# A change to a kernel

A Trainium2 kernel in Tile. Each change is traced through the code before it is run; then its result is given, and at the end why.

## The inputs

From the reference program:

~~~python
D_MODEL = 2048
BATCH = 1
SEQ = 512
DEPTH = 2
N_META = 16
GRID_W = 64
EPS = 1e-5
N_EVEN = (DEPTH + 1) // 2
N_ODD = DEPTH // 2
SSD_HEAD_DIM = 64
SSD_WIDTH = D_MODEL
SSD_HEADS = SSD_WIDTH // SSD_HEAD_DIM
SSD_GROUPS = 8
SSD_STATE = 128
SSD_GN = SSD_GROUPS * SSD_STATE
SSD_CONV = 5
SSD_CONV_CH = SSD_WIDTH + 2 * SSD_GN
CHUNK = 128
CONV_WIDTH = D_MODEL
CONV_KERNEL = 31
IN_E_SIZES = (SSD_WIDTH,
              SSD_WIDTH,
              SSD_GN,
              SSD_GN,
              SSD_HEADS,
              SSD_HEADS,
              CONV_WIDTH,
              CONV_WIDTH,
              CONV_WIDTH)
IN_E = sum(IN_E_SIZES)
OUT_E = SSD_WIDTH + CONV_WIDTH
NA_HEAD_DIM = 64
NA_WIDTH = D_MODEL
NA_HEADS = NA_WIDTH // NA_HEAD_DIM
NA_KH = 8
NA_KW = 16
IN_O = 4 * NA_WIDTH
kernel_name = "hybrid_ssd_conformer_natten_encoder"
_drawn_inputs = setup_inputs
def setup_inputs(seed: int = 0) -> dict:
    key = jax.random.key(seed)
    ks = jax.random.split(key, 24)
    f32 = jnp.float32
    ne, no = N_EVEN, N_ODD
    def nrm(k, shape, scale):
        return jax.random.normal(k, shape, f32) * scale
    dt0 = jnp.exp(jax.random.uniform(ks[6], (ne, 2, SSD_HEADS), f32, math.log(1e-3), math.log(1e-1)))
    return {
        "x": nrm(ks[0], (BATCH, SEQ, D_MODEL), 1.0),
        "meta_tokens": nrm(ks[1], (N_META, D_MODEL), 1.0),
        "e_norm_g": 1.0 + nrm(ks[2], (ne, D_MODEL), 0.02),
        "e_w_in": nrm(ks[3], (ne, D_MODEL, IN_E), D_MODEL ** -0.5),
        "e_conv_w": nrm(ks[4], (ne, SSD_CONV, SSD_CONV_CH), SSD_CONV ** -0.5),
        "e_conv_b": nrm(ks[5], (ne, SSD_CONV_CH), 0.02),
        "e_dt_bias": dt0 + jnp.log(-jnp.expm1(-dt0)),
        "e_A_log": jnp.log(jax.random.uniform(ks[7], (ne, 2, SSD_HEADS), f32, 1.0, 16.0)),
        "e_D": 1.0 + nrm(ks[8], (ne, SSD_HEADS), 0.1),
        "e_ssd_norm_g": 1.0 + nrm(ks[9], (ne, SSD_WIDTH), 0.02),
        "e_dw_w": nrm(ks[10], (ne, CONV_KERNEL, CONV_WIDTH), CONV_KERNEL ** -0.5),
        "e_dw_b": nrm(ks[11], (ne, CONV_WIDTH), 0.02),
        "e_ln_g": 1.0 + nrm(ks[12], (ne, CONV_WIDTH), 0.02),
        "e_ln_b": nrm(ks[13], (ne, CONV_WIDTH), 0.02),
        "e_w_out": nrm(ks[14], (ne, OUT_E, D_MODEL), OUT_E ** -0.5),
        "o_norm_g": 1.0 + nrm(ks[15], (no, D_MODEL), 0.02),
        "o_w_in": nrm(ks[16], (no, D_MODEL, IN_O), D_MODEL ** -0.5),
        "o_rpb": nrm(ks[17], (no, NA_HEADS, 2 * NA_KH - 1, 2 * NA_KW - 1), 0.1),
        "o_w_out": nrm(ks[18], (no, NA_WIDTH, D_MODEL), NA_WIDTH ** -0.5),
        "final_norm_g": 1.0 + nrm(ks[19], (D_MODEL,), 0.02),
    }
def setup_inputs(seed=0):
    import zlib
    import numpy as np
    out = dict(_drawn_inputs(seed))
    spreads = {}
    factors = {'e_norm_g': 3.063,
     'e_conv_b': 2.984,
     'e_ssd_norm_g': 4.989,
     'e_dw_b': 7.484,
     'e_ln_g': 8.0,
     'e_ln_b': 8.0,
     'o_norm_g': 8.0,
     'o_rpb': 8.0,
     'final_norm_g': 24.731,
     'e_D': 27.845}
    for name, (base, spread) in spreads.items():
        noise = np.random.default_rng([zlib.crc32(name.encode()), seed]).standard_normal(out[name].shape)
        drawn = base * np.exp(spread * noise) if base else spread * noise
        out[name] = __import__('jax').numpy.asarray(drawn.astype(out[name].dtype))
    for name, factor in factors.items():
        out[name] = (out[name] * factor).astype(out[name].dtype)
    return out
~~~

## The kernel

This version passes the check below. Parts that the changes do not touch are left out, as marked.

~~~python
from collections import deque
from contextlib import ExitStack
import numpy as np
import concourse.bacc as bacc
import concourse.bass as bass
import concourse.tile as tile
from concourse import mybir
from concourse._compat import with_exitstack
from concourse.bass_utils import run_bass_kernel_spmd
F32 = mybir.dt.float32
F32R = mybir.dt.float32r
AF = mybir.ActivationFunctionType
ALU = mybir.AluOpType
P = 128
D = 2048
KT = D // P
KH = KT // 2
NM = 16
S = 512
L = NM + S
HL = L // 2
GW = 64
# ... lines 23 to 26 left out
HD = 64
CH = 88
NC = L // CH
NH = 32
KC = 31
KW = 16
# ... lines 33 to 35 left out
RUN = 7 * 31 + 32 + 16
SOFF = tuple(16 * w - WIN0[w] + 7 * 31 + 31 for w in range(NWIN))
NK = GR * WC + NM
WIN = ((0, 208, ((0, 0, 8), (80, 8, 16)), 64), (64, NK, ((16, 0, WC),), 0), (208, NK, ((0, 0, WC),), 256), (336, 208, ((0, 8, 16), (144, 24, 8)), 128))
# ... lines 40 to 42 left out
for _n, _w in (("eg", 16), ("cw", 160), ("cb", 32), ("sg", 16), ("dw", 16 * KC), ("db", 16),
               ("lg", 16), ("lb", 16), ("og", 16), ("fg", 16), ("dd", 16), ("dtb", 1), ("al", 1)):
    PAR[_n] = (_o, _o + _w)
    _o += _w
NPAR = _o
SB_, CB_ = 7000, 6000
ORD = (5, 1, 2, 6, 7, 3, 4)
BANK = {5: "c", 1: "a", 2: "b", 6: "a", 7: "e", 3: "c", 4: "e"}
ORDF = (1, 2, 3, 6, 7, 5, 4)
BANKF = {1: "a", 2: "b", 3: "c", 6: "a", 7: "e", 5: "f", 4: "e"}
ORDT = (1, 2, 6, 7, 4, 5, 3)
BANKT = {1: "a", 2: "b", 6: "a", 7: "e", 4: "f", 5: "c", 3: "d"}
ORDL = (4, 2, 3, 1, 7, 5, 6)
BANKL = {4: "e", 2: "b", 3: "d", 1: "a", 7: "f", 5: "c", 6: "a"}
# ... lines 57 to 62 stand in the diff
NRES = 4
SMB = 5
POB = 1
ZLAG = 1
SBB = 2
CON = {}
_o = 0
for _n, _w in (("id", 128), ("sel", 64), ("mu", CH), ("ml", CH), ("am", NWIN * WC), ("one", 128)):
    CON[_n] = (_o, _o + _w)
    _o += _w
NCON = _o
@with_exitstack
def hybrid_encoder(ctx: ExitStack, tc: tile.TileContext, hT, win, wdt, wout, oin, oout, par, con,
# ... lines 76 to 78 left out
    cp = ctx.enter_context(tc.tile_pool(name="cp", bufs=1))
    ring = ctx.enter_context(tc.tile_pool(name="ring", bufs=16))
    wp = ctx.enter_context(tc.tile_pool(name="wp", bufs=3))
    tp = ctx.enter_context(tc.tile_pool(name="tp", bufs=2))
    dr = ctx.enter_context(tc.tile_pool(name="dr", bufs=1, space=bass.MemoryType.DRAM))
    pstack = ctx.enter_context(ExitStack())
    psp = [pstack.enter_context(tc.tile_pool(name="pp", bufs=2, space=bass.MemoryType.PSUM))]
# ... lines 86 to 89 left out
    def pool(**kw):
        return tc.tile_pool(reuse_waits="tile", **kw)
    def pr(n, a=0, b=None):
        lo, hi = PAR[n]
        return prm[:, lo + a:(hi if b is None else lo + b)]
    def cn(n):
        lo, hi = CON[n]
        return cst[:, lo:hi]
    ident = cn("id")
    ones = cn("one")
# ... lines 100 to 105 stand in the diff
    t4_d = dr.tile([KH, P, HL], F32, name="t4_d")
    h1_d = dr.tile([KT, P, L], F32, name="h1_d")
    o_d = dr.tile([KT, P, S], F32, name="o_d")
# ... lines 109 to 124 stand in the diff
    panels += [oout[m] for m in range(2 * NORMF)]
    panels += [(oout[2 * j], oout[2 * j + 1], 3 if j == NORMF else 2 * (j == KT // 2 - 1)) for j in range(NORMF, KT // 2)]
    halves = deque()
    todo = deque()
    pend = deque()
    AHEAD = 3
    wx = [None, None]
    def load(a, hf, pool=None, tag="raw", bufs=3):
        raw = (pool or wp).tile([P, KH, a.shape[2]], F32, name=tag, tag=tag, bufs=bufs)
        nc.sync.dma_start(raw, a[:, hf * KH:(hf + 1) * KH, :])
        return raw
    class Entry:
        def __init__(self, get, issue=None, post=None):
            self.get, self.issue, self.post, self.issued = get, issue, post, False
# ... lines 139 to 142 left out
    def block_ops(pa, pb, last=False):
        s = {}
        def start():
            s["y"] = load(pb, 0, wx[0], "wy", 2)
            nc.gpsimd.dma_start(s["y"], pb[:, KH:, :], accum_op=ALU.add)
# ... lines 148 to 152 left out
        def second():
            s["d"] = load(pb, 1)
            return s["y"]
        def both():
            keep("a", pa, 0)
            return keep("b", pa, 1, wx[0], "wb", 1)
        def two():
            s["z"] = wx[0].tile([P, KH, P], F32, name="wy", tag="wy", bufs=2)
            sum2("z", "y", "a", ALU.add)()
            sum2("b", "b", "z", ALU.add)()
        def left():
            s["z"] = wx[0].tile([P, KH, P], F32, name="wy", tag="wy", bufs=2)
# ... lines 165 to 217 left out
        raw, post = pend.popleft()
        M = raw.shape[2]
        wh = wp.tile([P, KH, M], F32R, name="wh", tag="wh")
# ... lines 221 to 230 left out
    def sproj(bt, evac, n=HL, order=ORD, bank=BANK, hook=None, mid=None):
        while len(halves) < AHEAD and (todo or pend):
            fetch()()
        banks = {}
        for i, b in enumerate(order):
            wh, wl, M = halves.popleft()
            new = bank[b] not in banks
            if new:
                banks[bank[b]] = wx[1].tile([P, 512], F32, name="pb", tag="pb")[:, :n]
            hs, ls, lo = bt[b]
            o = banks[bank[b]]
            for k in range(KH):
                for j, (w, u) in enumerate(((wh, hs[k]), (wh, ls[k]), (wl, hs[k]))):
                    nc.tensor.matmul(o, w[:, k, :], u[:, lo:lo + n], start=(new and k == 0 and j == 0),
                                     stop=(k == KH - 1 and j == 2), skip_group_check=not new)
                if mid and k == KH // 2:
                    mid(b)
            evac(b, o, banks)
            if pend:
                fetch()()
            if hook:
                hook(i)
    def proj(hs, ls, lo=0, N=HL):
        nb = 1 if N > HL else 2
        while len(halves) < AHEAD and (todo or pend):
            fetch()()
        ps = None
        for hf in range(2):
            wh, wl, M = halves.popleft()
            if ps is None:
                ps = psp[0].tile([P, nb, 512], F32, name="ps", tag="ps")
            for k in range(KH):
                kk = hf * KH + k
                for j, (w, u) in enumerate(((wh, hs[kk]), (wh, ls[kk]), (wl, hs[kk]))):
                    for n in range(nb):
                        nc.tensor.matmul(ps[:M, n, :N], w[:, k, :], u[:, lo + n * N:lo + (n + 1) * N],
                                         start=(kk == 0 and j == 0), stop=(kk == KT - 1 and j == 2))
            if pend:
                fetch()()
        return ps[:M, 0, :N] if nb == 1 else ps[:M, :, :N]
    def rtiles():
        hs = [ring.tile([P, L], F32R, name="rh", tag="rh") for _ in range(1)]
        ls = [ring.tile([P, L], F32R, name="rl", tag="rl") for _ in range(1)]
        return hs[0], ls[0]
    def split(src, g=None, n=L):
# ... lines 276 to 283 left out
    def colsum(acc, pool, tag):
        ps = pool.tile([P, 2, 512], F32, name="cs", tag=tag)
        for i in range(2):
            for j, a in enumerate(acc):
                nc.tensor.matmul(ps[:, i, :HL], ones, a[:, i * HL:(i + 1) * HL], start=(j == 0), stop=(j == len(acc) - 1))
        return ps[:, :, :HL]
    def rstd_row(acc, n, cw, pool, tag, dst=None, nb=2, mid=None):
        m = n // cw
        ps = pool.tile([P, nb, 512], F32, name="cs", tag=tag)
        acc = acc if isinstance(acc, list) else [acc]
        for j in range(m):
            for i, a in enumerate(acc):
                nc.tensor.matmul(ps[:cw, 0, j:j + 1], a[:, j * cw:(j + 1) * cw], ones[:, 0:1],
                                 start=(i == 0), stop=(i == len(acc) - 1))
        if mid:
            mid()
        r = tp.tile([P, 8], F32, name="r8", tag="r8", bufs=2)
        nc.vector.tensor_scalar(r[:cw, :m], ps[:cw, 0, :m], 1.0 / D, EPS, op0=ALU.mult, op1=ALU.add)
        nc.scalar.activation(r[:cw, :m], r[:cw, :m], AF.Sqrt)
        nc.vector.reciprocal(r[:cw, :m], r[:cw, :m])
        hn = m // 2
        rows = [pool.tile([P, nb, 512], F32, name="cr", tag=tag) for _ in range(2 // nb)]
        for j in range(m):
            i = j // hn
            nc.tensor.matmul(rows[i // nb][:, i % nb, (j % hn) * cw:(j % hn + 1) * cw], r[:cw, j:j + 1].to_broadcast([cw, P]),
                             ident[:cw, :cw], start=True, stop=True)
        rows = [t[:, :, :hn * cw] for t in rows]
        if dst is not None:
            for i, t in enumerate(rows):
                nc.vector.tensor_copy(h2(dst)[:, i * nb:(i + 1) * nb], t)
        return rows[0]
    rs0 = cp.tile([P, L], F32, name="rs0")
    rsa = cp.tile([P, L], F32, name="rsa")
    spare = [cp.tile([P, L + NM], F32, name=n) for n in ("accl", "accy")]
    accl, accy = (t[:, :L] for t in spare)
    bgs = deque()
    bgc = deque()
    def pump(q, budget):
        while budget > 0 and q:
            try:
# ... lines 324 to 329 stand in the diff
        psb = c0.enter_context(tc.tile_pool(name="psb", bufs=1, space=bass.MemoryType.PSUM))
        sp = c0.enter_context(tc.tile_pool(name="sp", bufs=1))
        dp = c0.enter_context(tc.tile_pool(name="dp", bufs=1))
        us, ls = [], []
        raws = []
        nc.gpsimd.memset(rs0[:, 0:1], 1.0)
        nc.scalar.activation(rs0[:, 0:1], rs0[:, 0:1], AF.Sqrt)
        first_x = sp.tile([P, 2, L], F32, name="hraw", tag="T", bufs=2)
        wd0 = load(wdt, 0)
        nc.sync.dma_start(first_x[:, 0], hT[0])
        wd1 = load(wdt, 1)
        todo.popleft()
        todo.popleft()
        todo.extendleft([Entry(lambda: wd1), Entry(lambda: wd0)])
        fetch()()
        for tag, n, bufs in (("T", 2, 2), ("T", 2, 2), ("cq", 2, 2), ("cq", 2, 2), ("xb", 4, 1), ("pv", 4, 1)):
            t = first_x if not raws else sp.tile([P, n, L], F32, name="hraw", tag=tag, bufs=bufs)
            for i in range(n):
                k = len(raws)
                if k:
                    nc.sync.dma_start(t[:, i], hT[k])
                raws.append(t[:, i])
# ... lines 352 to 355 left out
        for k in range(KT):
            h, l = split(raws[k], pr("eg", k, k + 1))
            us.append(h)
            ls.append(l)
        rs0h = h2(rs0)
        def squares(lo, hi):
            for k in range(lo, hi):
                ac, raw = (accy, accl)[k % 2], raws[k]
                nc.scalar.activation(ac if k < 2 else raw, raw, AF.Square)
# ... lines 365 to 373 left out
        xpi = [0]
        def conv5(ps, ct, tag, bufs):
            x = xp[xpi[0] % 2]
            xpi[0] += 1
            nc.vector.tensor_tensor(h2(x[:, 2:L + 2]), ps, rs0h, op=ALU.mult)
            o = sp.tile([P, L], F32, name="cv", tag=tag, bufs=bufs)
            wv = lambda j: pr("cw", 5 * ct + j, 5 * ct + j + 1)
            nc.scalar.activation(o, x[:, 2:L + 2], AF.Identity, bias=pr("cb", ct, ct + 1), scale=wv(2))
            for j in (0, 1, 3, 4):
# ... lines 383 to 407 stand in the diff
        first_b = []
        def first_glu():
            nc.vector.tensor_tensor(sg0, sg0, rs0, op=ALU.mult)
            nc.scalar.activation(sg0, sg0, AF.Sigmoid)
            nc.vector.tensor_tensor(sg0, sg0, rs0, op=ALU.mult)
            u = gp.tile([P, L + KC - 1], F32, name="up", tag="up", bufs=3)
# ... lines 414 to 420 stand in the diff
        squares(0, 8)
        ps = proj(us, ls)
        nc.scalar.activation(h2(sg0), ps, AF.Copy)
        squares(8, KT)
        pp0 = []
        rstd_row([accl, accy], L, CH, psb, "big", rs0, mid=lambda: pp0.append(proj(us, ls)))
        pv0 = pp0[0]
        pb0 = proj(us, ls)
        t4 = [sp.tile([P, 2, L], F32, name=f"dt{i}", tag=tg, bufs=2) for i, tg in enumerate(("T", "T", "cq", "cq"))]
        v, e, w, z, la, fc, wd, dexp = [t4[i // 2][:J, i % 2] for i in range(8)]
        first_glu()
        first_b.append(conv5(pb0, 16, "bT", 1))
        nc.vector.tensor_tensor(v, v0[:J], rs0[:J], op=ALU.mult)
        nc.vector.tensor_scalar_add(v, v, pr("dtb")[:J])
        nc.scalar.activation(e, v, AF.Abs)
        nc.scalar.activation(e, e, AF.Exp, scale=-1.0)
# ... lines 437 to 451 left out
        tc.keep_in_program_order(nc.scalar.activation(av, pr("al")[:J], AF.Exp))
# ... lines 453 to 455 left out
        nc.gpsimd.memset(rf[:, ::CH], 0.0)
# ... lines 457 to 459 left out
        nc.scalar.activation(fhl[:J], fc, AF.Copy)
# ... lines 461 to 478 left out
        for nm, src in (("fcol", fc), ("dcol", dt), ("wcol", wd)):
            pt = psb.tile([P, 512], F32, name="pt", tag="sm", bufs=2)
# ... lines 481 to 486 left out
        def ssd(g, bT, cT, xs, zs):
# ... lines 488 to 501 left out
            for c in range(NC):
                pt = psb.tile([P, 512], F32, name="pt", tag="sm", bufs=2)
# ... lines 504 to 513 left out
                st = psb.tile([P, 512], F32, name="st", tag="sm", bufs=2)
# ... lines 515 to 528 left out
            for i in range(2):
                gs, cs = [], []
                for j in range(2):
                    hl = 2 * i + j
                    hd = HPG * g + hl
                    T = sp.tile([CH, 2, L], F32, name="T", tag="T", bufs=2)
# ... lines 535 to 547 left out
                    nc.vector.tensor_tensor(cq[:, 1, :L - CH], cq[:, 1, :L - CH], cT[:, :L - CH], op=ALU.mult)
                    yield 1050
                    for d in range(2):
                        for c in range(NC):
                            sl = slice(c * CH, (c + 1) * CH)
                            nc.scalar.activation(T[:, d, sl], T[:, d, sl], AF.Copy, scale=dcol[:, c, d, hd:hd + 1])
                        nc.vector.tensor_tensor(T[:, d], T[:, d], cbs[d], op=ALU.mult)
                    yield 1900
                    nc.vector.tensor_tensor(T[:, 0], T[:, 0], T[:, 1], op=ALU.add)
                    yield 650
                    gs.append(T)
                    cs.append(cq)
                py = psb.tile([P, 2, 512], F32, name="py", tag="big")
                for c in range(NC):
                    sl = slice(c * CH, (c + 1) * CH)
                    terms = [[], []]
                    for j in range(2):
                        hs = slice((2 * i + j) * HD, (2 * i + j + 1) * HD)
                        terms[j].append((xb[:, c, hs], gs[j][:, 0, sl]))
                        if c > 0:
                            terms[j].append((pv[:, c - 1, 0, hs], cs[j][:, 0, sl]))
                        if c < NC - 1:
                            terms[j].append((pv[:, NC - 2 - c, 1, hs], cs[j][:, 1, sl]))
                    nt = len(terms[0])
                    for q in range(nt):
                        for j in range(2):
                            a, b = terms[j][q]
                            nc.tensor.matmul(py[j * HD:(j + 1) * HD, c // 3, (c % 3) * CH:(c % 3 + 1) * CH], a, b,
                                             start=(q == 0), stop=(q == nt - 1))
                ti = 2 * g + i
                y = xs[i]
                nc.vector.scalar_tensor_tensor(h2(y), h2(y), pr("dd", ti, ti + 1), py[:, :, :HL], op0=ALU.mult, op1=ALU.add)
                nc.vector.tensor_tensor(y, y, zs[i], op=ALU.mult)
                nc.gpsimd.dma_start(yz_d[ti], y)
                if ti == 0:
                    nc.scalar.activation(accy, y, AF.Square)
                else:
                    nc.scalar.activation(zs[i], y, AF.Square)
                    nc.vector.tensor_tensor(accy, accy, zs[i], op=ALU.add)
# ... lines 587 to 601 stand in the diff
            bgc.append(conv31(i, u))
            step()
        for g in range(NG):
            for i in range(gcut[g], gcut[g + 1]):
                if i:
                    glu_tile(i)
            bT = conv5(proj(us, ls), 16 + g, "bT", 1) if g else first_b[0]
            step()
            cT = conv5(proj(us, ls), 24 + g, "cT", 2)
            step()
            xs, zs = [], []
            for i in range(2):
                xs.append(conv5(proj(us, ls), 2 * g + i, "xs", 4))
                step()
            for i in range(2):
                ps = proj(us, ls)
                zt = sp.tile([P, L], F32, name="zt", tag="zt", bufs=2)
                nc.vector.tensor_tensor(h2(zt), ps, rs0h, op=ALU.mult)
                nc.scalar.activation(zt, zt, AF.Silu)
                zs.append(zt)
                step()
            bgs.append(ssd(g, bT, cT, xs, zs))
        for i in range(gcut[NG], KT):
            glu_tile(i)
# ... lines 626 to 694 stand in the diff
        for t, i in ((vT, 3 * p), (tk, 3 * p + 2)):
            src = vqk_d[i]
            q.dma_start(t[:, 80:464], src[:, 80:464])
            q.dma_start(two(t, 0, 480, 64), two(src, NM, 448, 64))
            q.dma_start(two(t, 64, 400, NM), two(src, 0, 0, NM))
        q.dma_start(tq, vqk_d[3 * p + 1, :, NM:])
        for a, t in enumerate(bts):
            q.dma_start(t, bass.AP(tensor=rpb.tensor, offset=rpb.offset + (2 * p + a) * 465 + 16,
# ... lines 703 to 717 stand in the diff
                yield hs, ls
        def tsplit(h, l, t, neg=False):
            if neg:
                nc.scalar.activation(h, t, AF.Copy, scale=-1.0)
                nc.vector.scalar_tensor_tensor(l, t, -1.0, h.bitcast(F32), op0=ALU.mult, op1=ALU.subtract)
            else:
                nc.scalar.activation(h, t, AF.Copy)
                nc.vector.tensor_tensor(l, t, h.bitcast(F32), op=ALU.subtract)
        def combos(src, g=None):
            ta, tb = [], []
            add = nc.vector.tensor_tensor
            for k in range(KH):
                x, y = stream(src(k)), stream(src(KH + k))
                if g is not None:
                    for t, kk in ((x, k), (y, KH + k)):
                        nc.scalar.activation(t, t, AF.Identity, scale=pr(g, kk, kk + 1))
# ... lines 734 to 742 left out
                ta.append(a)
                tb.append(b)
                yield
            yield ta, tb
        def fourth(hs, ls):
            ts = deque()
            for k in range(0, KH + 4, 2):
                now = [ts.popleft() for _ in range(2 if k >= 4 else 0)]
                for kk in range(k, min(k + 2, KH)):
                    t = slot("sr4")
                    nc.gpsimd.dma_start(t[:, :HL], t4_d[kk])
                    ts.append((hs[kk][:, HL:], ls[kk][:, HL:], t[:, :HL]))
# ... lines 755 to 762 left out
        def merge(x, y):
            u = ev.tile([P, HL], F32, name="u2", tag="u2", bufs=2)
            x1, x2, y1, y2 = x[:, :HL], x[:, HL:], y[:, :HL], y[:, HL:]
            vv, st = nc.vector.tensor_tensor, nc.vector.scalar_tensor_tensor
            def evac(n, p, banks):
                if n == 1:
                    nc.scalar.activation(x1, p, AF.Copy)
                elif n == 2:
                    vv(x1, x1, p, op=ALU.add)
                elif n == 6:
                    nc.scalar.activation(u, p, AF.Copy)
                    vv(y2, u, banks["c"], op=ALU.add)
                elif n == 7:
                    st(y2, y2, -1.0, p, op0=ALU.mult, op1=ALU.subtract)
                elif n == 3:
                    vv(x2, u, p, op=ALU.add)
                elif n == 4:
                    st(y1, u, -1.0, p, op0=ALU.mult, op1=ALU.subtract)
            return evac
        def merge_first(x, y):
            u = ev.tile([P, HL], F32, name="u2", tag="u2", bufs=2)
            x1, x2, y1, y2 = x[:, :HL], x[:, HL:], y[:, :HL], y[:, HL:]
            vv, st = nc.vector.tensor_tensor, nc.vector.scalar_tensor_tensor
            def evac(n, p, banks):
                if n == 1:
                    nc.scalar.activation(x1, p, AF.Copy)
                elif n == 2:
                    vv(x1, x1, p, op=ALU.add)
                elif n == 6:
                    nc.scalar.activation(u, p, AF.Copy)
                    vv(x2, u, banks["c"], op=ALU.add)
                elif n == 7:
                    st(y2, u, -1.0, p, op0=ALU.mult, op1=ALU.subtract)
                elif n == 5:
                    vv(x2, x2, p, op=ALU.add)
                    vv(y2, y2, p, op=ALU.subtract)
                elif n == 4:
                    st(y1, u, -1.0, p, op0=ALU.mult, op1=ALU.subtract)
            return evac
        def merge_last(x, y):
            x1, x2, y1, y2 = x[:, :HL], x[:, HL:], y[:, :HL], y[:, HL:]
            vv, cp = nc.vector.tensor_tensor, nc.scalar.activation
            def evac(n, p, banks):
                if n == 4:
                    cp(y1, p, AF.Copy, scale=-1.0)
                elif n == 2:
                    cp(x1, p, AF.Copy)
                elif n == 3:
                    cp(x2, p, AF.Copy)
                elif n == 1:
                    vv(x1, x1, p, op=ALU.add)
                elif n == 7:
                    cp(y2, p, AF.Copy, scale=-1.0)
                    vv(y1, y1, p, op=ALU.subtract)
                elif n == 5:
                    vv(x2, x2, p, op=ALU.add)
                    vv(y2, y2, p, op=ALU.subtract)
                elif n == 6:
                    vv(x2, x2, p, op=ALU.add)
                    vv(y1, y1, p, op=ALU.subtract)
                    vv(y2, y2, p, op=ALU.subtract)
            return evac
        filling = deque()
        near = {}
        def following(src, g):
            def go(hs, ls):
# ... lines 829 to 836 stand in the diff
                pre(m)
                ps = proj(hs, ls)
# ... lines 839 to 856 stand in the diff
                done(2 * j, x, None)
# ... lines 858 to 873 stand in the diff
                nc.vector.tensor_tensor(t, r, t, op=ALU.add)
            nc.sync.dma_start(pt_d[k], t)
        phase(lambda k: yz_d[k], "sg", done_a, after=following(lambda k: yb_d[k], None), pre=pre_a)
        acc1 = accy
# ... lines 878 to 884 stand in the diff
                res[m] = stream(pt_d[m]), stream(hT[m]) if m < 4 * NORM else None
        def done_b(m, t, ps):
            r0, r1 = res.pop(m)
            if r1 is not None:
# ... lines 889 to 895 stand in the diff
            nc.scalar.activation(r1[:, :NM], r0[:, :NM], AF.Copy)
            nc.scalar.activation(r1[:, NM:].rearrange("p (c r) -> p r c", r=GR), r0[:, NM:].rearrange("p (r c) -> p r c", r=GR), AF.Copy)
            nc.sync.dma_start(h1_d[m], r1)
            if m >= KT - 2:
                near[m] = r1
            if m == 0:
                nc.scalar.activation(acc1, r1, AF.Square)
            else:
                sq = tp.tile([P, L], F32, name="sq1", tag="st", bufs=2)
                nc.scalar.activation(sq, r1, AF.Square)
                nc.vector.tensor_tensor(acc1, acc1, sq, op=ALU.add)
        phase(lambda k: yb_d[k], None, done_b, after=following(lambda k: near.get(k, h1_d[k]), "og"), pre=pre_b)
        rs1, rsq = rs0, rsa
        def done_c(m, t, ps):
            if m == 0:
                rstd_row(acc1, L, CH, wx[1], "pb", rs1, 1)
# ... lines 912 to 918 stand in the diff
            if m == 4 * NORM:
                tq = tp.tile([P, L], F32, name="tq0", tag="st", bufs=2)[:, :S]
                o = PAR["cw"][0]
                ahead[0] = (spare[0], tq, spare[1], [prm[:, o + a * RUN:o + (a + 1) * RUN] for a in range(2)])
                load_pair(0, *ahead[0], nc.gpsimd)
        def restore(hs, ls):
            for k in range(KH):
                t = stream(h1_d[k])
                g = pr("og", k, k + 1)
                nc.scalar.activation(hs[k][:, HL:], t[:, HL:], AF.Identity, scale=g)
                nc.vector.scalar_tensor_tensor(ls[k][:, HL:], t[:, HL:], g, hs[k][:, HL:].bitcast(F32), op0=ALU.mult, op1=ALU.subtract)
                if k in (2, 5):
                    yield
            while True:
                yield
# ... lines 934 to 939 stand in the diff
        psb = c2.enter_context(pool(name="psd", bufs=1, space=bass.MemoryType.PSUM))
        ak = c2.enter_context(pool(name="ak", bufs=1))
        ap = c2.enter_context(pool(name="ap", bufs=1))
        am = cn("am").rearrange("p (w c) -> p w c", w=NWIN)
        bms, bmi = [], [0] * NWIN
        for w, (_, n, _, m) in enumerate(WIN):
            bms.append([ak.tile([P, n], F32, name=f"bm{w}{i}") for i in range(4)])
            for t in bms[w]:
                nc.gpsimd.memset(t[:, m:m + NM], 0.0)
# ... lines 949 to 953 left out
        class Pair:
            def __init__(self, p):
                self.p = p
                if p in ahead:
                    self.tk, self.tq, self.vT, self.bt = ahead[p]
                else:
                    self.vT, self.tk = (ak.tile([P, L + NM], F32, name=n, tag=n, bufs=2) for n in ("vT", "tk"))
                    self.tq = ak.tile([P, S], F32, name="tq", tag="tq", bufs=2)
                    self.bt = [ak.tile([P, RUN], F32, name="bt", tag="bt", bufs=4) for _ in range(2)]
                    load_pair(p, self.tk, self.tq, self.vT, self.bt, nc.sync)
                self.bm, self.sb, self.sm, self.mx, self.pT = {}, {}, {}, {}, {}
            def high(self):
                self.kh, self.kl = (ak.tile([P, L + NM], F32R, name=n, tag=n, bufs=2) for n in ("kh", "kl"))
                self.qh, self.ql = (ak.tile([P, S], F32R, name=n, tag=n, bufs=2) for n in ("qh", "ql"))
                nc.scalar.activation(self.kh, self.tk, AF.Copy)
                nc.scalar.activation(self.qh, self.tq, AF.Copy)
# ... lines 970 to 972 left out
            def values(self):
                self.vt = ak.tile([P, 6, P], F32, name="vt", tag="vt", bufs=2)
                for i0, i1 in ((0, 4), (4, 6)):
                    pt = psb.tile([P, 512], F32, name="ptv", tag="sm", bufs=SMB)
# ... lines 977 to 981 left out
            def bias(self):
# ... lines 983 to 992 left out
            def scores(self, ws):
# ... lines 994 to 999 left out
                for w in ws:
                    st, n = WIN[w][:2]
                    for a in range(2):
                        pqs[a, w] = psb.tile([P, 512], F32, name="pq", tag="sm", bufs=SMB)
                    for j, (x, y) in enumerate(((self.qh, self.kh), (self.ql, self.kh), (self.qh, self.kl))):
                        for a in range(2):
                            hs = slice(a * HD, (a + 1) * HD)
# ... lines 1007 to 1019 left out
            def turn(self, a):
# ... lines 1021 to 1029 left out
                pb = psb.tile([P, 512], F32, name="pb", tag="sm", bufs=SMB)
# ... lines 1031 to 1042 left out
            def mix(self, o, zt=None):
                for w in range(NWIN):
                    nq = len(PLAN[w])
                    for q, it in enumerate(PLAN[w]):
                        for a in range(2):
                            hs = slice(a * HD, (a + 1) * HD)
# ... lines 1049 to 1058 left out
            ps = psp[0].tile([P, 1, 512], F32, name="ps", tag="ps")[:, 0]
# ... lines 1060 to 1183 left out
        hs, ls = hs2, ls2
    with ExitStack() as c3:
# ... lines 1186 to 1188 left out
        wx[1] = c3.enter_context(pool(name="psf", bufs=4, space=bass.MemoryType.PSUM))
        wx[0] = c3.enter_context(pool(name="wf", bufs=1))
        SH = S // 2
# ... lines 1192 to 1219 left out
        def square(m, t, lo=0, hi=S):
            if m in (0, 2 * NORMF):
                nc.scalar.activation((accy if m else accl)[:, :S], t, AF.Square)
            else:
                sq = tp.tile([P, L], F32, name="sq2", tag="st", bufs=2)[:, :S]
# ... lines 1225 to 1231 left out
        def after(m, t):
# ... lines 1233 to 1240 left out
        gen = combos()
        for m in range(2 * NORMF):
            r1 = residual(m)
# ... lines 1244 to 1265 left out
        bt = {1: (hs[:KH], ls[:KH], 0), 2: (hs[KH:], ls[KH:], 0), 3: (hs[KH:], ls[KH:], SH), 4: (hs[:KH], ls[:KH], SH),
              5: (t1, t2, 0), 7: (t1, t2, SH), 6: (t3, t4, 0)}
        gen = fourth()
        sum_, rhs_, sqs = {}, {}, [[], []]
        def sums(h):
            sum_[h] = psr.tile([P, 512], F32, name="cs", tag="r", bufs=2)
# ... lines 1272 to 1285 left out
        order = list(reversed(range(KT)))
        def row(h):
            ps = psp[0].tile([P, 1, 512], F32, name="ps", tag="ps")[:, 0, :SH]
# ... lines 1289 to 1292 left out
        def scale(h, rw, ms, qs=(nc.sync, nc.sync)):
# ... lines 1294 to 1384 left out
def _constants():
# ... lines 1386 to 1395 left out
    for w in range(NWIN):
        c = 16 * w + np.arange(P) // GR
        cs = np.clip(c - KW // 2, 0, GW - KW)
# ... lines 1399 to 1404 left out
def layout(inp):
    f = {k: np.asarray(v) for k, v in inp.items()}
    c = np.ascontiguousarray
    hT = c(np.concatenate([f["meta_tokens"], f["x"][0]], axis=0).T).reshape(KT, P, L)
# ... lines 1409 to 1411 left out
    win = pan(np.concatenate([w[:, :6144], w[:, 6208:]], axis=1), 96)
    wdt = pan(w[:, 6144:6208], 1)[0]
    wo = f["e_w_out"][0]
    wout = np.stack([pan(wo[:D], KT), pan(wo[D:], KT)])
# ... lines 1416 to 1419 left out
    def taps(a):
        k, n = a.shape
        return a.reshape(k, n // P, P).transpose(2, 1, 0).reshape(P, -1)
    par = np.zeros((P, NPAR), np.float32)
    for n, a in (("eg", chan(f["e_norm_g"][0])), ("cw", taps(f["e_conv_w"][0])), ("cb", chan(f["e_conv_b"][0])),
                 ("sg", chan(f["e_ssd_norm_g"][0])), ("dw", taps(f["e_dw_w"][0])), ("db", chan(f["e_dw_b"][0])),
                 ("lg", chan(f["e_ln_g"][0])), ("lb", chan(f["e_ln_b"][0])), ("og", chan(f["o_norm_g"][0])),
                 ("fg", chan(f["final_norm_g"])), ("dd", chan(np.repeat(f["e_D"][0], HD))),
                 ("dtb", f["e_dt_bias"][0].reshape(64, 1)), ("al", f["e_A_log"][0].reshape(64, 1))):
# ... lines 1429 to 1445 left out
~~~

## The check

Each version is built for the chip and then run in the instruction-level simulator with its race detector on. The run must end, and the outputs must be finite and agree with the reference within bounds. A version can fail by a data race, a semaphore race, a deadlock, NaN or inf, wrong values, a read of memory that it has not written, or a refusal by the build. The simulator fills memory that was never written with NaN and refuses most reads of bytes that still belong to an earlier tile. Tile gives a tile its slot at its first write; tiles of one tag take their slots in the order in which the code first writes them, while other ready work may be reordered; a deadlock over slots is found when the kernel is built.

## Change 1, to the kernel above

~~~diff
--- before.py
+++ after.py
@@ -57,6 +57,9 @@
 NORM = 2
 NORMF = 2
 EARLY = 4
+NPROD = (9, 4)
+LATEC = 12
+SIDE = 1300
 SRB, SRC = 5, 3
 NPRE = 14
 LATE = (5, 5, 4)
@@ -100,6 +103,7 @@
     def h2(ap):
         return ap.rearrange("p (a b) -> p a b", a=2)
     yz_d = dr.tile([KT, P, L], F32, name="yz_d")
+    zb_d = dr.tile([KT, P, L], F32, name="zb_d")
     cv_d = dr.tile([KT, P, L], F32, name="cv_d")
     pt_d = dr.tile([KT, P, L], F32, name="pt_d")
     yb_d = dr.tile([KT, P, L], F32, name="yb_d")
@@ -109,16 +113,15 @@
     vqk_d = dr.tile([3 * KT, P, L], F32, name="vqk_d")
     panels = [wdt]
     glu = lambda i: [win[80 + i], win[64 + i]]
-    gcut = [0, 1, 2, 3, 4, 6, 7, 8, 10]
+    gcut = [0, 1, 3, 5, 7, 8, 10, 11, 13]
     for g in range(NG):
         for i in range(gcut[g], gcut[g + 1]):
             panels += glu(i)
         panels += [win[32 + g], win[40 + g], win[16 + 2 * g], win[17 + 2 * g], win[2 * g], win[2 * g + 1]]
     for i in range(gcut[NG], KT):
         panels += glu(i)
-    panels += [win[48 + m] for m in range(KT)]
     vqk = [oin[b + p] for p in range(KT) for b in (32, 0, 16)]
-    for seq in ([wout[0, (m + 2 * NORM) % KT] for m in range(KT)], [wout[1, m] for m in range(KT)], vqk):
+    for seq in ([win[48 + m] for m in range(KT)], [wout[0, (m + 2 * NORM) % KT] for m in range(KT)], [wout[1, m] for m in range(KT)], vqk):
         panels += seq[:2 * NORM]
         panels += [(seq[2 * j], seq[2 * j + 1], 3 if j == NORM else int(2 * j + 2 == len(seq))) for j in range(NORM, len(seq) // 2)]
     panels += [oin[48 + p] for p in range(KT)]
@@ -324,6 +327,17 @@
                 budget -= next(q[0])
             except StopIteration:
                 q.popleft()
+    def side(budget, n=2):
+        if bgc:
+            for _ in range(n):
+                bgc[0].more()
+            pump(bgc, budget)
+        else:
+            pump(bgs, budget)
+    def drain(limit):
+        while len(bgc) > limit:
+            bgc[0].more()
+            pump(bgc, 620)
     gstack = ctx.enter_context(ExitStack())
     gp = gstack.enter_context(tc.tile_pool(name="gp", bufs=1))
     with ExitStack() as c0:
@@ -383,25 +397,45 @@
                 nc.vector.scalar_tensor_tensor(o, x[:, j:j + L], wv(j), o, op0=ALU.mult, op1=ALU.add)
             nc.scalar.activation(o, o, AF.Silu)
             return o
-        def conv31(i, u):
-            wv = lambda j: pr("dw", KC * i + j, KC * i + j + 1)
-            a0 = gp.tile([P, L], F32, name="a0", tag="a0", bufs=1)
-            a1 = gp.tile([P, L], F32, name="a1", tag="a1", bufs=1)
-            nc.scalar.activation(a0, u[:, 15:15 + L], AF.Identity, bias=pr("db", i, i + 1), scale=wv(15))
-            nc.scalar.activation(a1, u[:, 14:14 + L], AF.Identity, scale=wv(14))
-            rest = [j for j in range(KC) if j not in (14, 15)]
-            for q, j in enumerate(rest):
-                a = (a0, a1)[q % 2]
-                nc.vector.scalar_tensor_tensor(a, u[:, j:j + L], wv(j), a, op0=ALU.mult, op1=ALU.add)
+        class conv31:
+            def __init__(self, i, u):
+                self.i, self.u = i, u
+                self.main, self.prods = self.taps(), None
+            def wv(self, j):
+                return pr("dw", KC * self.i + j, KC * self.i + j + 1)
+            def __next__(self):
+                return next(self.main)
+            def taps(self):
+                i, u, wv = self.i, self.u, self.wv
+                a0 = gp.tile([P, L], F32, name="a0", tag="g3", bufs=3)
+                a1 = gp.tile([P, L], F32, name="a1", tag="g3", bufs=3)
+                nc.scalar.activation(a0, u[:, 15:15 + L], AF.Identity, bias=pr("db", i, i + 1), scale=wv(15))
+                nc.scalar.activation(a1, u[:, 14:14 + L], AF.Identity, scale=wv(14))
+                rest = [j for j in range(KC) if j not in (14, 15)]
+                n = NPROD[i >= LATEC]
+                self.prods = self.products(a1, rest[:n])
+                for j in rest[n:]:
+                    nc.vector.scalar_tensor_tensor(a0, u[:, j:j + L], wv(j), a0, op0=ALU.mult, op1=ALU.add)
+                    yield 620
+                while self.prods:
+                    yield 1e9
+                nc.vector.tensor_tensor(a0, a0, a1, op=ALU.add)
+                nc.gpsimd.dma_start(cv_d[i], a0)
                 yield 620
-            nc.vector.tensor_tensor(a0, a0, a1, op=ALU.add)
-            nc.gpsimd.dma_start(cv_d[i], a0)
-            yield 620
-            if i == 0:
-                nc.scalar.activation(accl, a0, AF.Copy)
-            else:
-                nc.vector.tensor_tensor(accl, accl, a0, op=ALU.add)
-            yield 620
+                if i == 0:
+                    nc.scalar.activation(accl, a0, AF.Copy)
+                else:
+                    nc.vector.tensor_tensor(accl, accl, a0, op=ALU.add)
+                yield 620
+            def products(self, a1, js):
+                for j in js:
+                    p = tp.tile([P, L], F32, name="pt", tag="st", bufs=2)
+                    nc.scalar.activation(p, self.u[:, j:j + L], AF.Identity, scale=self.wv(j))
+                    nc.gpsimd.dma_start(a1, p, accum_op=ALU.add)
+                    yield
+            def more(self):
+                if self.prods and next(self.prods, self) is self:
+                    self.prods = None
         def pads(u):
             nc.gpsimd.memset(u[:, 0:15], 0.0)
             nc.gpsimd.memset(u[:, L + 15:L + 30], 0.0)
@@ -414,7 +448,7 @@
             pads(u)
             nc.vector.tensor_tensor(h2(u[:, 15:L + 15]), pv0, h2(sg0), op=ALU.mult)
             bgc.append(conv31(0, u))
-        sg0 = gp.tile([P, L], F32, name="sg", tag="sig", bufs=1)
+        sg0 = gp.tile([P, L], F32, name="sg", tag="g3", bufs=3)
         v0 = sp.tile([P, L], F32, name="v0", tag="xs", bufs=4)
         ps = proj(us, ls)
         nc.scalar.activation(h2(v0)[:J], ps, AF.Copy)
@@ -587,15 +621,16 @@
                 yield 2100
         def step():
             pump(bgs, SB_)
-            pump(bgc, CB_)
+            side(CB_)
         def glu_tile(i):
             ps = proj(us, ls)
-            sg = gp.tile([P, L], F32, name="sg", tag="sig", bufs=1)
+            sg = gp.tile([P, L], F32, name="sg", tag="g3", bufs=3)
             nc.vector.tensor_tensor(h2(sg), ps, rs0h, op=ALU.mult)
             nc.scalar.activation(sg, sg, AF.Sigmoid)
             nc.gpsimd.tensor_tensor(sg, sg, rs0, op=ALU.mult)
             step()
             ps = proj(us, ls)
+            drain(2)
             u = gp.tile([P, L + KC - 1], F32, name="up", tag="up", bufs=3)
             pads(u)
             nc.vector.tensor_tensor(h2(u[:, 15:L + 15]), ps, h2(sg), op=ALU.mult)
@@ -626,69 +661,18 @@
         pump(bgs, 1e9)
     sstack = ctx.enter_context(ExitStack())
     sr = [sstack.enter_context(pool(name="sr", bufs=SRB, side="right"))]
-    srn = [0]
+    srn, more = [0], [False]
     def slot(name="srt"):
-        i = srn[0] % (SRB + SRC) if len(sr) > 1 else 0
+        i = srn[0] % (SRB + SRC if more[0] else SRB)
         srn[0] += 1
-        return sr[i >= SRB].tile([P, L], F32, name=name, tag="srt")
+        if i < SRB:
+            return sr[0].tile([P, L], F32, name=name, tag="srt")
+        return gp.tile([P, L], F32, name=name, tag="g3", bufs=3)
     def stream(src, q=nc.gpsimd):
         t = slot()
         if src is not None:
             q.dma_start(t, src)
         return t
-    ready = {}
-    with ExitStack() as c1:
-        psb = c1.enter_context(pool(name="psc", bufs=1, space=bass.MemoryType.PSUM))
-        zb = c1.enter_context(pool(name="zbp", bufs=14))
-        big = c1.enter_context(pool(name="big", bufs=16))
-        rp = c1.enter_context(pool(name="rp", bufs=1))
-        mu = accl
-        zbs = []
-        xc = []
-        acq = rp.tile([P, L], F32, name="acq")
-        def ln():
-            nc.vector.tensor_scalar_mul(h2(mu), colsum([accl], psb, "cs"), 1.0 / D)
-            yield 600
-            for i in range(KT):
-                t = big.tile([P, L], F32, name="xc", tag="xc")
-                nc.gpsimd.dma_start(t, cv_d[i])
-                nc.vector.tensor_tensor(t, t, mu, op=ALU.subtract)
-                xc.append(t)
-                sq = tp.tile([P, L], F32, name="sq", tag="st", bufs=2)
-                if i == 0:
-                    nc.scalar.activation(acq, t, AF.Square)
-                else:
-                    nc.scalar.activation(sq, t, AF.Square)
-                    nc.vector.tensor_tensor(acq, acq, sq, op=ALU.add)
-                yield 1250
-            rsl = mu
-            rstd_row(acq, L, CH, psb, "cs", rsl)
-            yield 1500
-            for i in range(KT):
-                while len(zbs) <= i:
-                    yield 1000
-                nc.vector.scalar_tensor_tensor(xc[i], xc[i], pr("lg", i, i + 1), rsl, op0=ALU.mult, op1=ALU.mult)
-                nc.scalar.activation(xc[i], xc[i], AF.Silu, bias=pr("lb", i, i + 1))
-                nc.vector.tensor_tensor(xc[i], xc[i], zbs[i], op=ALU.mult)
-                nc.gpsimd.dma_start(yb_d[i], xc[i])
-                yield 1250
-        for m in range(KT):
-            ps = proj(us, ls)
-            t = zb.tile([P, L], F32, name="zb", tag="zb")
-            nc.vector.tensor_tensor(h2(t), ps, rs0h, op=ALU.mult)
-            nc.scalar.activation(t, t, AF.Silu)
-            zbs.append(t)
-            if bgc:
-                pump(bgc, 7000)
-                if not bgc:
-                    bgs.append(ln())
-            else:
-                pump(bgs, 7000)
-            if m == KT - 3:
-                for k in range(SRB):
-                    ready[k] = stream(yz_d[k], nc.sync)
-        pump(bgs, 1e9)
-    gstack.close()
     def load_pair(p, tk, tq, vT, bts, q):
         def two(ap, o, step, n):
             return bass.AP(tensor=ap.tensor, offset=ap.offset + o, ap=[list(ap.ap[0]), [step, 2], [1, n]])
@@ -703,15 +687,16 @@
                                    ap=[[1, KW], [31, GR], [1, RUN]]))
     ahead = {}
     with ExitStack() as c1:
-        sr.append(c1.enter_context(pool(name="sr2", bufs=SRC)))
         wx[1] = c1.enter_context(pool(name="pse", bufs=4, space=bass.MemoryType.PSUM))
         tr = c1.enter_context(pool(name="tr", bufs=KH))
         wx[0] = c1.enter_context(pool(name="wx", bufs=1))
         ev = c1.enter_context(pool(name="ev", bufs=1))
+        def xy(n):
+            return gp.tile([P, L + KC - 1], F32, name=n, tag="up", bufs=3)[:, :L]
         def fill(src, g, q=nc.gpsimd):
             hs, ls = [], []
             for k in range(KT):
-                t = src(k) if k in near else ready.pop(k) if k in ready else stream(src(k), q)
+                t = src(k) if k in near else stream(src(k), q)
                 h, l = split(t, None if g is None else pr(g, k, k + 1))
                 hs.append(h)
                 ls.append(l)
@@ -829,8 +814,8 @@
                 filling.append(fill(src, g))
                 return filling[0]
             return go
-        def phase(src, g, done, n2=KT // 2, after=None, pre=lambda m: None):
-            for hs, ls in filling.popleft() if filling else fill(src, g, nc.sync):
+        def phase(src, g, done, n2=KT // 2, after=None, pre=lambda m: None, given=None, drain=True):
+            for hs, ls in given or filling.popleft():
                 pass
             gen = combos(src, g)
             for m in range(2 * NORM):
@@ -839,18 +824,26 @@
                 done(m, None, ps)
                 for _ in range(KH // (2 * NORM)):
                     next(gen)
+                side(2 * SIDE)
             ta, tb = next(gen)
             bt = blocks(hs, ls, ta, tb)
             gen = fourth(hs, ls)
             for j in range(NORM, n2):
-                x, y = (ev.tile([P, L], F32, name=n, tag="xy", bufs=3) for n in ("cx", "cy"))
+                x, y = (xy(n) for n in ("cx", "cy"))
                 pre(2 * j)
                 pre(2 * j + 1)
-                if j == NORM:
-                    sproj(bt, merge_first(x, y), order=ORDF, bank=BANKF, hook=lambda i: next(gen, None))
-                elif j < n2 - 1:
-                    sproj(bt, merge(x, y), hook=lambda i: next(gen, None))
+                if j < n2 - 1:
+                    def hook(i):
+                        next(gen, None)
+                        if j > NORM and i in (0, 2, 4):
+                            side(SIDE)
+                    if j == NORM:
+                        sproj(bt, merge_first(x, y), order=ORDF, bank=BANKF, hook=hook)
+                    else:
+                        sproj(bt, merge(x, y), hook=hook)
                 else:
+                    if drain:
+                        side(1e9)
                     tail = after(hs, ls)
                     sproj(bt, merge_last(x, y), order=ORDL, bank=BANKL,
                           hook=lambda i: [next(tail) for _ in range(LATE[i - 3])] if 3 <= i < 6 else None)
@@ -858,16 +851,56 @@
                 done(2 * j + 1, y, None)
             return hs, ls
         res = {}
+        mu, rsl, nzb = accl, rsa, [0]
+        def ln():
+            ps = colsum([accl], psp[0], "ps")
+            nc.vector.tensor_scalar_mul(h2(mu), ps, 1.0 / D)
+            yield 600
+            for i in range(KT):
+                t = stream(cv_d[i])
+                nc.vector.tensor_tensor(t, t, mu, op=ALU.subtract)
+                nc.gpsimd.dma_start(cv_d[i], t)
+                if i == 0:
+                    nc.scalar.activation(rsl, t, AF.Square)
+                else:
+                    sq = tp.tile([P, L], F32, name="sq", tag="st", bufs=2)
+                    nc.scalar.activation(sq, t, AF.Square)
+                    nc.vector.tensor_tensor(rsl, rsl, sq, op=ALU.add)
+                yield 1300
+            rstd_row(rsl, L, CH, psp[0], "ps", rsl)
+            yield 1500
+            for i in range(KT):
+                while nzb[0] <= i:
+                    yield 1e9
+                t, z = stream(cv_d[i]), stream(zb_d[i])
+                nc.vector.scalar_tensor_tensor(t, t, pr("lg", i, i + 1), rsl, op0=ALU.mult, op1=ALU.mult)
+                nc.scalar.activation(t, t, AF.Silu, bias=pr("lb", i, i + 1))
+                nc.vector.tensor_tensor(t, t, z, op=ALU.mult)
+                nc.gpsimd.dma_start(yb_d[i], t)
+                yield 1300
+        def done_z(m, t, ps):
+            if t is None:
+                drain(max(0, 2 - m))
+                more[0] = m > 2
+                t = xy("cx")
+                nc.vector.tensor_tensor(h2(t), ps, rs0h, op=ALU.mult)
+            else:
+                nc.vector.tensor_tensor(t, t, rs0, op=ALU.mult)
+            nc.scalar.activation(t, t, AF.Silu)
+            nc.sync.dma_start(zb_d[m], t)
+            nzb[0] = m + 1
+        bgs.append(ln())
+        phase(lambda k: hT[k], "eg", done_z, after=following(lambda k: yz_d[k], "sg"), given=[(us, ls)], drain=False)
         def pre_a(m):
             if m >= 2 * NORM:
                 res[m] = stream(hT[(m + 2 * NORM) % KT])
         def done_a(m, t, ps):
             if m == 0:
-                rstd_row(accy, L, CH, wx[1], "pb", rsa, 1)
+                rstd_row(accy, L, CH, wx[1], "pb", rs0, 1)
             if t is None:
-                t = ev.tile([P, L], F32, name="cx", tag="xy", bufs=3)
+                t = xy("cx")
                 nc.scalar.activation(h2(t), ps, AF.Copy)
-            nc.vector.tensor_tensor(t, t, rsa, op=ALU.mult)
+            nc.vector.tensor_tensor(t, t, rs0, op=ALU.mult)
             k = (m + 2 * NORM) % KT
             if m >= 2 * NORM:
                 r = res.pop(m)
@@ -878,7 +911,7 @@
         def pre_b(m):
             if m < 2 * NORM:
                 for k in ([0, 1] if m == 0 else [m + 1] if m + 1 < 2 * NORM else []):
-                    r = ev.tile([P, L], F32, name="cx", tag="xy", bufs=3)
+                    r = xy("cx")
                     nc.sync.dma_start(r, pt_d[k])
                     res[k] = r, None
             else:
@@ -889,7 +922,7 @@
                 nc.vector.tensor_tensor(r0, r0, r1, op=ALU.add)
             if t is None:
                 nc.vector.tensor_tensor(h2(r0), h2(r0), ps, op=ALU.add)
-                r1 = ev.tile([P, L], F32, name="cx", tag="xy", bufs=3)
+                r1 = xy("cx")
             else:
                 nc.vector.tensor_tensor(r0, r0, t, op=ALU.add)
                 r1 = t
@@ -912,7 +945,7 @@
                 nc.vector.tensor_scalar_mul(rsq, rs1, -0.125)
             row = rsq if m % 3 == 1 else rs1
             if t is None:
-                t = ev.tile([P, L], F32, name="cx", tag="xy", bufs=3)
+                t = xy("cx")
                 nc.scalar.activation(h2(t), ps, AF.Copy)
             nc.vector.tensor_tensor(t, t, row, op=ALU.mult)
             nc.sync.dma_start(vqk_d[m], t)
@@ -934,6 +967,7 @@
         us, ls = phase(lambda k: h1_d[k], "og", done_c, len(vqk) // 2, after=restore)
     wx[0] = None
     sstack.close()
+    gstack.close()
     pstack.close()
     psp[0] = pstack.enter_context(pool(name="pz", bufs=2, space=bass.MemoryType.PSUM))
     with ExitStack() as c2:
~~~

### Trace

1. Inventory, in diff order.
- New constants `NPROD`, `LATEC`, `SIDE`.
- DRAM tile `zb_d`.
- `gcut` gives more GLU tiles to early groups; the `win[48+m]` panels become a blocked sequence.
- New helpers `side` and `drain`.
- `conv31` is now a class; `a0`, `a1` and `sg` share gp tag `g3` (3 slots); part of the taps goes by accumulating DMA.
- `step` uses `side`; `glu_tile` calls `drain(2)`.
- `slot` uses `sr` (5) and, once `more[0]` is set, `g3` (3).
- The old z phase with its pools is removed; `xy` uses gp tag `up`.
- `phase` gets `given` and `drain`; `ln` is rewritten and `done_z` is new.
- Phase a writes `rs0` instead of `rsa`; `gstack` closes later.

2. Is `conv31` a valid queue item? `pump` calls `next(q[0])` and `__next__` forwards to `self.main`; its StopIteration reaches the `except` and pops the item. Before the first `next`, `prods` is None, so `more` does nothing. There are 29 taps in `rest`: `rest[:9]` are products and `rest[9:]` is 20 main taps; from i=12 the split is 4 and 25. No tap is lost. `while self.prods: yield 1e9` ends a pump, and every `side` or `drain` round calls `more` first, so the tenth call returns the sentinel and clears `prods`. Python makes progress.

3. Are the accumulating DMAs ordered? `a1` is first written by ACT, then by `dma_start(a1, p, accum_op=ALU.add)` up to nine times, then read by the DVE add. The Trainium skill's DMA page warns that an accumulate loses a write landing in between and asks for the earlier DMA's semaphore. All of these name the tile `a1`, a write-after-write chain for which Tile emits waits. They issue from GpSimd, as accumulate requires, with F32 on both sides. `p` has tag `st` with 2 slots and is released by its DMA.

4. Can `g3` run out in the SSD part? The worst case is `a0`, `a1` of one conv plus one `sg`: 3. The next conv starts only after the previous one's last add into `accl`; `sg` is last read when `u` is written, before the next `sg`. Three slots suffice.

5. `up` has 3 slots. `drain(2)` leaves at most 2 queued convs before the new `u`. In `done_z`, m=0 drains to 2 and takes one; m=1 drains to 1, leaving one conv, the m=0 tile and the new one; m=2 drains to 0. It fits. `sg` may be live inside `drain(2)`, which step 4 already counted.

6. `gcut` runs from 0 to 13, and the tail makes 13, 14 and 15. Panels and calls use the same ranges. Could `bT` with one slot be asked for too early? After `ssd(g)` is appended, at least one `glu_tile` with two steps precedes the next `bT`. The minimum was also one before, and an empty `bgc` now gives `bgs` more budget, never less. Early groups gain steps and g=4 still has one tile.

7. Panels for z: four plain (win 48 to 51), then tuples for j=2..7, with flag 3 at j=2 and 1 at j=7. Consumption is 4 `proj` calls and 6 `sproj` calls with first, middle and last orders. Tuples use `wx[0]`, which is opened with c1 before `phase`. Eight plain halves precede them, the same distance as from the old c1 opening to its tuples.

8. Phase z operands: `given=[(us, ls)]` are ring tiles split with `eg`; `combos` streams `hT` with `eg`; `done_z` multiplies by `rs0` in both branches. `filling` is empty, but `given` is truthy. Its tail fills from `yz_d`, complete since `pump(bgs, 1e9)`, so phase a's `filling.popleft()` finds it. The parameter `drain` shadows the function only inside `phase`; `done_z` calls the outer one.

9. When does `ln` run? `accl` must hold all sixteen convs. `bgc` is emptied at m=2 and only then does `side` reach `bgs`. m=2: 600, i=0, i=1. m=3: i=2, 3. j=2: none. j=3..6: three each, i=4..15. j=7 has no side. Phase a: m=0 gives rstd and B0, m=1..3 give B1..B6, j=3 B7..9, j=4 B10..12, j=5 B13..15. `nzb` is 16 by then. `side(1e9)` at j=7 finds nothing left, and precedes the `yb_d` fill.

10. Row buffers: `ln` owns `rsa` and `accl` through phase a. `done_a` therefore writes `rs0`, whose last reader `done_z` is earlier in the code. Phase c reuses `rsa` and `rs0` only later. `rstd_row(rsl, ..., rsl)` reads `rsl` by matmul before the copy writes it.

11. PSUM: `colsum` and `rstd_row` take [P, 2, 512] from `psp` tag `ps`, 2 slots of 2 banks, plus 4 banks in `pse`: 8. They run after `done` has evacuated `ps`; `rstd_row` needs two tiles, which exist. DVE operands have one PSUM input each.

12. Stream slots: could `t` and `z` both need `g3` while residuals are held? In phase a, j=3, `pre_a` holds requests p and p+1; the three side calls make six more, p+2 to p+7. Eight consecutive requests map to eight distinct positions, 5 in `sr` and 3 in `g3`. No wrap occurs while a pair is needed together. At j=2 `fourth` may exceed the window, but each of its tiles is consumed independently of later loads, so no cycle shows. `more[0]` turns true at m=3, after all conv tiles are finished. Part of the slot use in the body of `combos` is left out.

13. DRAM: `cv_d[i]` is read, centred, rewritten, then read again in B; Tile tracks these DRAM tiles. `zb_d[m]` is written before B reads it.

14. Space and closing: c1 loses three `sr2` and three `xy` tiles and keeps gp with three `g3` and three slightly wider `up` tiles, 3 × 128 = 384 bytes more. The full total cannot be formed. `gstack` closes after c1 and `sstack`, with gp then on top of the left side.

15. Weighing: no printed line yields a fault. The riskiest new access is the chain of accumulates into `a1`; the shared tile name, with Tile's waits, closes it. Second is the two-tile B step of `ln` beside held residuals, closed by the count of eight. The forecast is a pass, with doubt left for space and for omitted lines.

Verdict before the run: it passes the check (chance of passing: 79 in 100).

### Result

The version passed the check. It also gave the right result on a Trainium2 chip.

## Why change 1 passed

A near version deadlocked:

~~~text
DeadlockException: Deadlock detected!
Tile sr4_18339 (needed by I-18340, InstDMACopy from kernel.py::738) is waiting for a slot of tag 'a1' of pool 'gp' (bufs=1); all of that tag's slots are held by srt_18198.
Tile srt_19571 (needed by I-19572, InstDMACopy from kernel.py::674) is waiting for a slot of tag 'a0' of pool 'gp' (bufs=1); all of that tag's slots are held by srt_18722.
Tile srt_19583 (needed by I-19584, InstDMACopy from kernel.py::674) is waiting for a slot of tag 'sig' of pool 'gp' (bufs=1); all of that tag's slots are held by srt_18962.
[cut]
~~~

From that version to this one (the hunks that bear on the fault; 3 others are left out):

~~~diff
--- before.py
+++ after.py
@@ -408,6 +408,6 @@
             def taps(self):
                 i, u, wv = self.i, self.u, self.wv
-                a0 = gp.tile([P, L], F32, name="a0", tag="a0", bufs=1)
-                a1 = gp.tile([P, L], F32, name="a1", tag="a1", bufs=1)
+                a0 = gp.tile([P, L], F32, name="a0", tag="g3", bufs=3)
+                a1 = gp.tile([P, L], F32, name="a1", tag="g3", bufs=3)
                 nc.scalar.activation(a0, u[:, 15:15 + L], AF.Identity, bias=pr("db", i, i + 1), scale=wv(15))
                 nc.scalar.activation(a1, u[:, 14:14 + L], AF.Identity, scale=wv(14))
@@ -449,5 +449,5 @@
             nc.vector.tensor_tensor(h2(u[:, 15:L + 15]), pv0, h2(sg0), op=ALU.mult)
             bgc.append(conv31(0, u))
-        sg0 = gp.tile([P, L], F32, name="sg", tag="sig", bufs=1)
+        sg0 = gp.tile([P, L], F32, name="sg", tag="g3", bufs=3)
         v0 = sp.tile([P, L], F32, name="v0", tag="xs", bufs=4)
         ps = proj(us, ls)
@@ -625,5 +625,5 @@
         def glu_tile(i):
             ps = proj(us, ls)
-            sg = gp.tile([P, L], F32, name="sg", tag="sig", bufs=1)
+            sg = gp.tile([P, L], F32, name="sg", tag="g3", bufs=3)
             nc.vector.tensor_tensor(h2(sg), ps, rs0h, op=ALU.mult)
             nc.scalar.activation(sg, sg, AF.Sigmoid)
@@ -668,5 +668,5 @@
         if i < SRB:
             return sr[0].tile([P, L], F32, name=name, tag="srt")
-        return gp.tile([P, L], F32, name=name, tag=("a0", "a1", "sig")[i - SRB], bufs=1)
+        return gp.tile([P, L], F32, name=name, tag="g3", bufs=3)
     def stream(src, q=nc.gpsimd):
         t = slot()
@@ -825,5 +825,5 @@
                 for _ in range(KH // (2 * NORM)):
                     next(gen)
-                side(9000)
+                side(2 * SIDE)
             ta, tb = next(gen)
             bt = blocks(hs, ls, ta, tb)
@@ -836,5 +836,6 @@
                     def hook(i):
                         next(gen, None)
-                        side(SIDE, 1)
+                        if j > NORM and i in (0, 2, 4):
+                            side(SIDE)
                     if j == NORM:
                         sproj(bt, merge_first(x, y), order=ORDF, bank=BANKF, hook=hook)
~~~

The easiest place to break is the stream rotation in phases a and b, where `pre_a` and `pre_b` hold residual tiles from `stream` through a whole `sproj`. Meanwhile `fourth` requests more tiles, and in this version `ln` does too in phase a.

`slot` only picks a pool by count: five requests go to `sr`, then three to `gp`. In the near version each of those three had its own one-slot tag, `("a0", "a1", "sig")[i - SRB]`. A held tile there blocked every later request sent to that tag, even with the other two free. `side(SIDE, 1)` also ran in every call of `hook`, j == NORM included, but there `ln` had ended before any residual was held.

The message shows it: an `sr4` tile waits for `a1`, held by `srt_18198`, and two `srt` tiles wait for `a0` and `sig`. The holders are likely residuals, whose release follows matmuls that need `fourth`'s rows; the cut message names neither their role nor the phase.

Now all three slots share `tag="g3", bufs=3`, so two held residuals still leave one. `if j > NORM and i in (0, 2, 4)` keeps `ln` out of the block where `fourth` loads, and makes later blocks request 2 + 6 = 8. The rule, that a tile needs a free slot of its own tag, comes from the message. Whether the tag or the pacing alone would suffice is not run.

The trace in hindsight. Step 12 decided it and was only partly right. Its "Eight consecutive requests map to eight distinct positions" is true of the count, but a position is not a slot: the count picks the pool, and any free slot of that pool's tag serves. At j=2, two residuals and the eight `sr4` tiles of `fourth` are ten requests, so the count does wrap past held residuals. The step closed this with "each of its tiles is consumed independently of later loads", which does not free a slot that a residual holds. The near run shows an `sr4` tile waiting on a held `srt`. The sharing of one `g3` tag by three slots, which the step did not weigh, and the absence of `side` at j == NORM keep it safe. Step 12 also leaves out phase b, where `pre_b` makes four `stream` requests before the blocks j=2 and j=3. Step 6 is wrong that g=4 "still has one tile": the old `gcut` gave it two (4 and 5), the new one gives it one (7); the minimum over the groups stays one. The recounts of steps 2, 9 and 11 hold. The result settles the space doubt of step 14 and step 12's doubt over the left-out part of the `combos` body.

To carry over. When a rotation sends streamed tiles to borrowed slots, count per tag how many tiles are held across a block against its `bufs`, including background requests made inside that block; one-slot tags block even when a neighbour is free.
